# A change to a kernel

A Trainium2 kernel in raw Bass. Each change is traced through the code before it is run; then its result is given, and at the end why.

## The inputs

From the reference program:

~~~python
D_MODEL = 1024
BATCH = 1
SEQ = 256
DEPTH = 1
GRID_W = 64
CTX_LEN = 256
MLA_HEADS = 8
MLA_NOPE = 64
MLA_ROPE = 32
MLA_QK = MLA_NOPE + MLA_ROPE
MLA_V = 64
Q_LORA = 384
KV_LORA = 256
NA_HEADS = 8
NA_DIM = 64
NA_WIN_H = 8
NA_WIN_W = 16
MIX_WIDTH = MLA_HEADS * MLA_V + NA_HEADS * NA_DIM
Q_COLS = Q_LORA + NA_HEADS * NA_DIM
KV_COLS = KV_LORA + MLA_ROPE + 2 * NA_HEADS * NA_DIM
N_GROUPS = 4
EXPERTS_PER_GROUP = 4
N_EXPERTS = N_GROUPS * EXPERTS_PER_GROUP
TOP_K_IN_GROUP = 2
D_EXPERT = 512
Q_BLOCK = 128
ROPE_THETA = 10000.0
NORM_EPS = 1e-6
MASK_VALUE = -1e30
CHUNK = 64
D_MIX = D_MODEL
HEAD_DIM = 64
N_HEADS_A = 8
N_HEADS_B = 8
D_A = N_HEADS_A * HEAD_DIM
D_B = N_HEADS_B * HEAD_DIM
SG_BLOCK = 128
D_FF = 2816
CONV_W = 3
EPS = 1e-6
D_IN = 2 * D_A + 3 * D_B + N_HEADS_B
_drawn_inputs = setup_inputs
def setup_inputs(seed=0):
    out = dict(first_inputs(seed))
    for name, value in second_inputs(seed + 1).items():
        if name != "x":
            out[name + "_2"] = value
    return out
def setup_inputs(seed=0):
    import zlib
    import numpy as np
    out = dict(_drawn_inputs(seed))
    spreads = {}
    factors = {'b_mod': 2.728,
     'norm_attn_g': 8.0,
     'norm_ffn_g': 4.956,
     'q_a_norm_g': 8.0,
     'kv_a_norm_g': 8.0,
     'na_rel_bias': 4.467,
     'b_router_group': 8.0,
     'b_router_expert': 8.0,
     'norm_mix_g_2': 3.508,
     'sg_ln_g_2': 7.938,
     'norm_ffn_g_2': 11.191,
     'b_conv_2': 22.955,
     'norm_final_g_2': 21.554,
     'sg_b_2': 3.254}
    for name, (base, spread) in spreads.items():
        noise = np.random.default_rng([zlib.crc32(name.encode()), seed]).standard_normal(out[name].shape)
        drawn = base * np.exp(spread * noise) if base else spread * noise
        out[name] = __import__('jax').numpy.asarray(drawn.astype(out[name].dtype))
    for name, factor in factors.items():
        out[name] = (out[name] * factor).astype(out[name].dtype)
    return out
~~~

## The kernel

This version passes the check below. Parts that the changes do not touch are left out, as marked.

~~~python
from contextlib import ExitStack
import concourse.bass as bass
from concourse import mybir
P = 128
T = 256
D = 1024
KD = D // P
NT = T // P
H = 8
HD = 64
QK = 96
NOPE, ROPE = 64, 32
QL, KVL = 384, 256
# ... lines 14 to 18 left out
EPS = 1e-6
# ... lines 20 to 25 left out
SLOTS = 6
SLOT = 4096
# ... lines 28 to 34 stand in the diff
L_IN2 = L_MOE + 3 * NE
L_OUT2 = L_IN2 + 5
L_UP = L_OUT2 + 2
N_UP = NP // 2
L_DOWN = L_UP + N_UP
N_DOWN = (NP + 3) // 4
# ... lines 41 to 47 stand in the diff
        return (3, 4, 5, 2, 3,  4, 5)[n - L_IN2]
    if n < L_DOWN:
        return 2 + (n - L_UP) % 2
    return (4, 5, 3, 2, 4, 5)[n - L_DOWN]
def last_in_slot(n):
    before = [m for m in range(n) if slot_of(m) == slot_of(n)]
    return before[-1] if before else None
def landed_count(n):
    first = L_IN2 if n >= L_IN2 else 0
    return 16 * sum(1 for m in range(first, n + 1) if slot_of(m) == slot_of(n))
def columns(widths):
    at, out = 0, {}
    for name, w in widths:
        out[name] = at
        at += w
    return out, at
VEC, NVEC = columns([("c", 16), ("b_mod", 48), ("g_attn", 8), ("g_ffn", 8), ("g_qa", 3), ("g_kva", 2),
# ... lines 65 to 83 stand in the diff
BANK2 = [0, 1, 2, 3, 5, 4, 0, 1, 4, 5, 0, 6, 4, 5, 6, 7, 6, 7, 6, 7]
SG_BANK = (2, 3)
# ... lines 86 to 89 left out
def chunks(prod, loads, narrow):
    out = []
    for n, (kind, i, _e) in enumerate(prod):
        if kind in narrow:
            first, cols = narrow[kind]
            out.append((loads[kind], 0, KD, first + i * cols, cols, n))
        elif kind in loads and i == 0:
# ... lines 97 to 99 left out
CHUNK1 = chunks(PROD, {"ql": L_QL, "kvl": L_KVL, "naq": L_NAQ, "nak": L_NAK, "nav": L_NAV},
# ... lines 101 to 112 left out
def copied(prod, n):
    e = prod[n][2]
    return e, sum(1 for p in prod[:n + 1] if p[2] == e)
# ... lines 116 to 126 left out
def block_pair_kernel(nc, xT_d, ctxT_d, vec_d, row_d, con_d, w_mod, w_in, w_uq, w_ukv, bias_d, w_out,
                      wr_d, w_gate, w_up, w_down, w_in2, wf_d, sgw_d, w_out2, w_up2, w_down2, gfin_d, out_d):
    with ExitStack() as ctx:
        def sb(name, shape):
            return ctx.enter_context(nc.sbuf_tensor(name, shape, F32))
        def sem(name):
            return ctx.enter_context(nc.semaphore(name))
        banks = [ctx.enter_context(nc.psum_tensor(f"banks{i}", [P, 2, 512], F32)) for i in range(4)]
        bank = [banks[i // 2][:, i % 2, :] for i in range(8)]
        with ExitStack() as first:
            def sb_first(name, shape):
                return first.enter_context(nc.sbuf_tensor(name, shape, F32))
            ring = sb_first("ring", [P, SLOTS, SLOT])
# ... lines 140 to 142 left out
            arena = sb_first("arena", [P, 9216])
        with ExitStack() as early:
            def sb_early(name, shape):
                return early.enter_context(nc.sbuf_tensor(name, shape, F32R))
# ... lines 147 to 150 left out
        def sb_r(name, shape):
            return ctx.enter_context(nc.sbuf_tensor(name, shape, F32R))
# ... lines 153 to 160 left out
        xT = sb("xT", [P, KD, T])
        att = sb("att", [P, 4, 512])
        con = sb("con", [P, NCON])
# ... lines 164 to 166 left out
        rstd = sb("rstd", [P, 512])
# ... lines 168 to 172 left out
        mod = sb("mod", [P, 48, 2])
        A1 = sb("A1", [P, KD, 2])
# ... lines 175 to 183 left out
        ctxT = osb[:, :, :].rearrange("p a (b t) -> p (a b) t", t=T)
        hT = arena[:, 0:4096].rearrange("p (k t) -> p k t", t=2 * T)
# ... lines 186 to 193 left out
        modp = mixT[:, :, :].rearrange("p a t -> p (a t)")
# ... lines 195 to 205 left out
        naq = arena[:, 4096:5120].rearrange("p (i t) -> p i t", t=T)
        nak = arena[:, 5120:7168].rearrange("p (i t) -> p i t", t=2 * T)
        nav = arena[:, 7168:9216].rearrange("p (j n) -> p j n", n=512)
# ... lines 209 to 221 left out
        kr = mixT[:, 4:6, :].rearrange("p a t -> p (a t)")
# ... lines 223 to 227 left out
        ident = con[:, CON["ident"]:CON["ident"] + P]
        tri = con[:, CON["tri"]:CON["tri"] + P]
        upper = con[:, CON["upper"]:CON["upper"] + P]
        upper_ones = con[:, CON["upper"]:CON["upper"] + 2 * P]
        ones = con[:, CON["ones"]:CON["ones"] + P]
        namask = con[:, CON["namask"]:CON["namask"] + 64]
        same, turn, rot = (con[:, CON[name]:CON[name] + P] for name in ("same", "turn", "rot"))
        cos, sin = (con[:, CON[name]:CON[name] + T] for name in ("cos", "sin"))
# ... lines 236 to 242 stand in the diff
            return big[:, 3072 + 512 * (h % 2):3584 + 512 * (h % 2)].rearrange("p (j t) -> p j t", t=T)
        def chunk_src(chunk, c):
            load, k, nk, col, cols, _ = chunk[c]
# ... lines 246 to 248 left out
        def chunk_part(part, chunk, c):
            _, _, nk, _, cols, _ = chunk[c]
# ... lines 251 to 256 left out
        def down_half_of(d, half):
            at = (2 * (d % 2) + half) * D
# ... lines 259 to 262 left out
        def v_(name, i, n=1):
            return vec[:, VEC[name] + i:VEC[name] + i + n]
# ... lines 265 to 267 left out
        mod_streamed, mod_copied, mod_picked = sem("mod_streamed"), sem("mod_copied"), sem("mod_picked")
        mod_first = sem("mod_first")
        in_x, in_ctx, in_vec, in_con, in_row = sem("in_x"), sem("in_ctx"), sem("in_vec"), sem("in_con"), sem("in_row")
# ... lines 271 to 277 stand in the diff
        normed = sem("normed")
        in_rest, inv2 = sem("in_rest"), sem("inv2")
        in_wf, f_part, f_copied = sem("in_wf"), sem("f_part"), sem("f_copied")
        spread, y_made = sem("spread"), sem("y_made")
        shifted, shifted_lo = sem("shifted"), sem("shifted_lo")
        chunk_hi, chunk_lo = [sem(f"chunk_hi{i}") for i in range(2)], [sem(f"chunk_lo{i}") for i in range(2)]
        strip_read = sem("strip_read")
        prod_ready, prod_a, prod_d = sem("prod_ready"), sem("prod_a"), sem("prod_d")
        lat_sq, lat_ss, lat_var, lat_std, lat_done = (sem("lat_sq"), sem("lat_ss"), sem("lat_var"),
                                                      sem("lat_std"), sem("lat_done"))
# ... lines 288 to 318 left out
        out_done = sem("out_done")
# ... lines 320 to 327 stand in the diff
                return chunk_lo[0], max(c for c in range(len(CHUNK1)) if CHUNK1[c][0] == n) + 1
            if n < L_MOD2:
                return prod_ready, product(PROD, *{L_UQ: ("uq", 3), L_UKV: ("vm", 3)}[n])
# ... lines 331 to 335 left out
                return chunk_lo[1], max(c for c in range(len(CHUNK2)) if CHUNK2[c][0] == n) + 1
# ... lines 337 to 342 stand in the diff
        def yacc(m):
# ... lines 344 to 351 left out
        NORM_STEP, SUMMED, NORMED, SQUARED = [0, 2, 3, 4], [0, None, 2, 3], [0, None, 16, 24], [None, None, 0, 8]
        TAIL = 4
# ... lines 354 to 359 stand in the diff
            def issue(n, src, cols=SLOT):
# ... lines 361 to 379 stand in the diff
            issue(L_NAV, *w_in_part("nav"))
            issue(L_UQ, w_uq, 3 * 768)
            issue(L_UKV, w_ukv, 2 * 1024)
# ... lines 383 to 386 left out
            def expert_loads(i, before=None):
                for j in range(6):
                    n = L_MOE + j
                    if before is None:
                        sp.wait_ge(*((proj_out, KD) if slot_of(n) < 3 else through(last_in_slot(n))))
                    else:
                        sp.wait_ge(used, before + (j + 1))
                    src = (w_gate, w_up, w_down)[j // 2][i * 2 + j % 2]
                    sp.dma_start(ring[:, slot_of(n), :], src).then_inc(landed[slot_of(n)], 16)
# ... lines 396 to 398 left out
            sp.wait_ge(turns_ready, 1)
# ... lines 400 to 404 left out
            for n in range(5):
                if n < 4:
                    sp.wait_ge(used, more * 48 + (43, 44, 45, 48)[n])
# ... lines 408 to 412 left out
            with sp.Fori(0, (N_UP - 1) // 2 - 1) as i:
                for e in range(2):
                    sp.wait_ge(wide_lo, i * 8 + (4 * e + 4))
                    sp.dma_start(ring[:, slot_of(L_UP + e), :], w_up2[i * 2 + (2 + e)]
                                 ).then_inc(landed2[slot_of(L_UP + e)], 16)
# ... lines 418 to 421 left out
            for q in range(NT):
                for half in range(2):
                    cols = slice(half * 512, (half + 1) * 512)
                    sp.wait_ge(row_out, 2 * q + half + 1)
                    sp.dma_start(out_d[q * P:(q + 1) * P, cols], outtok[:, q, cols]).then_inc(out_done, 16)
# ... lines 427 to 432 stand in the diff
            pool.wait_ge(kr_done, 1)
# ... lines 434 to 459 left out
            pool.wait_ge(prod2_a, copied(PROD2, at2("nck", 3))[1])
# ... lines 461 to 466 left out
            pool.dma_start(g_row, gfin_d.broadcast_to([P, D])).then_inc(in_gfin, 16)
        @block.scalar
        def _(act):
            steps = [0]
            def link(ins):
                steps[0] += 1
                ins.then_inc(astep, 1)
                act.wait_ge(astep, steps[0])
            act.dma_start(vec[:, :], vec_d).then_inc(in_vec, 16)
            act.dma_start(con[:, 0:CON_FIRST], con_d[:, 0:CON_FIRST]).then_inc(in_con, 16)
            act.wait_ge(in_vec, 16)
            act.wait_ge(mod_first, 2)
# ... lines 479 to 508 stand in the diff
                act.wait_ge(prod_ready, n + 1)
                scale = 1.0
                if kind == "ql":
# ... lines 512 to 525 left out
                elif kind == "kn":
                    nc.scalar.activation(kT[nope_rows(0), 2 * i, :], src[nope_rows(0), :], ACT.Copy)
                    dst, src = kT[nope_rows(1), 2 * i + 1, :], src[nope_rows(1), :]
# ... lines 529 to 539 stand in the diff
                    nc.scalar.activation(rq, rq, ACT.Sqrt).then_inc(lat_std, 1)
                    nc.scalar.activation(rkv, rkv, ACT.Sqrt).then_inc(lat_std, 1)
                for c in chunks_after(CHUNK1, n):
# ... lines 543 to 557 left out
            def pair_copies(s):
                q = PAIRS[s][2]
                for e in range(2):
# ... lines 561 to 563 left out
                    nc.scalar.activation(ptT1[:, e, :, q * P:(q + 1) * P],
                                         bank[4 + e].rearrange("p (j t) -> p j t", t=P), ACT.Copy).then_inc(A["pt"], 1)
            for s in range(LAST + 2):
# ... lines 567 to 574 left out
                if s == 13:
                    act.wait_ge(mod_streamed, N_MOD)
                    nc.scalar.activation(modp2, bank[7], ACT.Copy).then_inc(mod_copied, 1)
# ... lines 578 to 752 left out
            for k in range(KD):
                act.wait_ge(normed, NORMED[3] + k + 1)
                nc.scalar.activation(h2_hi[:, k, :], h2[:, k, :], ACT.Copy).then_inc(h2_hi_done, 1)
            for half in range(2):
                up_hi(1, half)
            def pair(i, j, first=False, last=False):
# ... lines 759 to 771 left out
                for g in range(2):
                    at = i * 4 + (j + 22 * g)
                    nc.scalar.activation(yconv[:, b, g, :], bank[j % 4][:, g * T:(g + 1) * T], ACT.Identity,
                                         bias=vec[:, bass.ds(at + VEC["b_conv"], 1)],
                                         scale=vec[:, bass.ds(at + (VEC["w_conv"] + 88), 1)]).then_inc(conv0, 1)
# ... lines 777 to 791 left out
            for q in range(NT):
# ... lines 793 to 797 left out
                nc.scalar.activation(rs[:, 4 + q:5 + q], rs[:, 4 + q:5 + q], ACT.Sqrt).then_inc(row_std, 1)
# ... lines 799 to 805 stand in the diff
                arrive(n)
                w = slot(n, KD)
                for k in range(KD):
                    g = 32 * (k % 4)
                    last = nc.tensor.matmul(bank[b][g:g + 32, :], cs[:, k, C_AT - row:C_AT - row + 32], w[:, k, :],
                                            start=(first and k < 4), stop=(final and k >= 4), skip_group_check=True)
                last.then_inc(mod_streamed, 1)
# ... lines 813 to 844 stand in the diff
                last.then_inc(lat_ss, 1)
                for k in range(2):
                    last = nc.tensor.matmul(bank[5][:, :], ones, attf[:, 768 + 512 * k:1280 + 512 * k],
# ... lines 848 to 860 stand in the diff
                                                start=(part is w_hi and x is x_hi and k == 0),
                                                stop=(x is x_lo and k == KD - 1))
                return last
# ... lines 864 to 875 left out
            def strip_product(stage, chunk, cs_, dst, x_hi, x_lo, release=None, ks=range(KD)):
                for k in ks:
                    c = cs_[k // 2]
                    if k % 2 == 0:
                        pe.wait_ge(chunk_hi[stage], c + 1)
                        pe.wait_ge(chunk_lo[stage], c + 1)
# ... lines 882 to 885 left out
                    last = nc.tensor.matmul(dst, x_lo[:, k, :], chunk_part(w_hi, chunk, c)[:, k % 2, :],
                                            start=False, stop=(k == KD - 1))
# ... lines 888 to 894 stand in the diff
                bank_free(PROD, n, prod_a, prod_d)
                dst = bank[n % 4]
                if kind in loads and i == 0:
                    arrive(loads[kind])
# ... lines 899 to 911 stand in the diff
                elif kind in ("uq", "ur"):
# ... lines 913 to 916 left out
                    at = (i if kind == "uq" else 4 + i) * P
# ... lines 918 to 925 left out
                elif kind == "vm":
                    w = ring[:, slot_of(L_UKV), 0:2048].rearrange("p (k n) -> p k n", k=2)
                    for k in range(2):
# ... lines 929 to 935 stand in the diff
                elif kind == "rotq":
                    pe.wait_ge(prod_a, copied(PROD, UQ_FIRST)[1])
                    pe.wait_ge(prod_d, copied(PROD, UQ_FIRST + 1)[1])
# ... lines 939 to 979 left out
            pe.wait_ge(prod_a, total(PROD, "A"))
            pe.wait_ge(prod_d, total(PROD, "D"))
# ... lines 982 to 1004 left out
            def pair_values(i):
# ... lines 1006 to 1009 left out
                for j in range(4):
                    for e in range(2):
                        last = nc.tensor.matmul(bank[6][HD * e:HD * (e + 1), 0:T],
                                                v[:, j, (2 * hp + e) * HD:(2 * hp + e + 1) * HD], ptT1[:, e, j, :],
# ... lines 1014 to 1020 stand in the diff
                last.then_inc(mod_picked, 1)
            def out_part(stage, chunk, c, m, ks):
                high, low = chunk_part(w_hi, chunk, c + m), chunk_part(w_lo, chunk, c + m)
# ... lines 1024 to 1029 left out
            def out_split(stage, c, m):
                pe.wait_ge(chunk_hi[stage], c + m + 1)
                pe.wait_ge(chunk_lo[stage], c + m + 1)
# ... lines 1033 to 1036 left out
            def turn_x(k):
                pe.wait_ge(resid, k + 1)
                for q in range(NT):
                    last = nc.tensor.matmul(xtok(q, k // 4)[:, (k % 4) * P:(k % 4 + 1) * P], xT[:, k, q * P:(q + 1) * P],
                                            ident, is_transpose=True, start=(k % 4 == 0), stop=(k % 4 == 3),
# ... lines 1042 to 1433 left out
        def _(dve):
            steps = [0]
            def link(ins):
                steps[0] += 1
                ins.then_inc(vstep, 1)
                dve.wait_ge(vstep, steps[0])
            V = nc.vector
            def bc(ap, axis, shape):
                return ap.unsqueeze(axis).broadcast_to(shape)
            def low_part(dst, src, high):
                return V.tensor_tensor(dst, src, high.bitcast(F32), ALU.subtract)
            def chunk_to_lo(stage, chunk, c):
                dve.wait_ge(chunk_hi[stage], c + 1)
                low_part(chunk_part(w_lo, chunk, c), chunk_src(chunk, c), chunk_part(w_hi, chunk, c)
                         ).then_inc(chunk_lo[stage], 1)
# ... lines 1449 to 1451 left out
            dve.wait_ge(in_vec, 16)
            V.tensor_tensor(g_sq[:, :, 1], v_("g_final", 0, 8), v_("g_final", 0, 8), ALU.mult).then_inc(mod_first, 1)
            V.scalar_tensor_tensor(g_both[:, :], v_("g_final", 0, 8), D ** 0.5, v_("g_mix2", 0, 8), ALU.mult, ALU.mult
                                   ).then_inc(mod_first, 1)
            dve.wait_ge(sumsq, SUMMED[0] + 1)
# ... lines 1457 to 1491 stand in the diff
                dve.wait_ge(prod_ready, n + 1)
                if kind == "ql":
# ... lines 1494 to 1496 left out
                elif kind == "kr":
                    link(V.tensor_copy(tiny[:, 14:16], bank[4][:, T:T + 2]))
                    for half in range(2):
                        at = slice(half * T, (half + 1) * T)
# ... lines 1501 to 1515 left out
                        ins = V.tensor_copy(kT[nope_rows(e), 2 * i + e, :], src[nope_rows(e), :])
# ... lines 1517 to 1522 stand in the diff
                    ins = V.tensor_tensor(rtmp[:, 0, :], src[:, 0:T], sin, ALU.mult)
                elif kind == "rotq":
                    ins = V.tensor_tensor(rtmp, src[:, :].rearrange("p (r t) -> p r t", t=T), bc(sin, 1, [P, 2, T]), ALU.mult)
                ins.then_inc(prod_d, 1)
                if kind == "rotk":
                    dve.wait_ge(prod_d, copied(PROD, n)[1])
                    V.tensor_tensor(kr[:, 0:T], kr[:, 0:T], rtmp[:, 0, :], ALU.add).then_inc(kr_done, 1)
                if kind == "rotq":
                    link(V.tensor_tensor(qr, qr, bc(cos, 1, [P, 2, T]), ALU.mult))
                    dve.wait_ge(prod_d, copied(PROD, n)[1])
                    for h in range(4):
# ... lines 1534 to 1539 stand in the diff
                    V.tensor_scalar(rkv, bank[5][:, :], 1.0 / KVL, EPS, ALU.mult, ALU.add).then_inc(lat_var, 1)
# ... lines 1541 to 1547 stand in the diff
                    for k in range(2):
                        V.scalar_tensor_tensor(kvlat[:, k, :], kvlat[:, k, :], v_("g_kva", k), rkv, ALU.mult, ALU.mult
# ... lines 1550 to 1565 left out
            def pair_scale(s):
# ... lines 1567 to 1570 left out
                for e in range(2):
                    at = att[:, 2 * (s % 2) + e, :]
                    V.tensor_scalar(at, at, rinv[:, u + e:u + e + 1], None, ALU.mult).then_inc(A["scaled"], 1)
            def pair_outputs(i):
                dve.wait_ge(A["pv"], i + 1)
                high, src = mix_hi[0][:, i, :], bank[6][:, 0:T]
# ... lines 1577 to 1583 stand in the diff
                link(V.scalar_tensor_tensor(A2[:, :], mod[:, 32:40, 0], 1.0, v_("g_ffn", 0, 8), ALU.add, ALU.mult))
# ... lines 1585 to 1630 left out
            V.tensor_tensor(wr_x, wr[:, :, :], bc(A2[:, :], 2, [P, KD, 32]), ALU.mult).then_inc(wr_scaled, 1)
# ... lines 1632 to 1906 left out
            for q in range(NT):
# ... lines 1908 to 1913 left out
                for half in range(2):
                    cols = slice(half * 512, (half + 1) * 512)
                    V.scalar_tensor_tensor(outtok[:, q, cols], ytok(q, half)[:, :], rs[:, 4 + q:5 + q], g_row[:, cols],
                                           ALU.mult, ALU.mult).then_inc(row_out, 1)
def kernel(**inputs):
# ... lines 1919 to 1937 left out
    con = _np.zeros((P, NCON), _np.float32)
# ... lines 1939 to 1949 left out
    half = ROPE // 2
    inv = (_np.float32(10000.0) ** (-_np.arange(0, half, 2, dtype=_np.float32) / _np.float32(half))).astype(_np.float32)
    pos = _np.arange(T)
    ang = _np.concatenate([(pos // GRID_W).astype(_np.float32)[:, None] * inv,
                           (pos % GRID_W).astype(_np.float32)[:, None] * inv], axis=1).T
    con[:, CON["cos"]:CON["cos"] + T] = _np.tile(_np.cos(ang), (8, 1))
# ... lines 1956 to 1963 stand in the diff
    dr = k[None] // GRID_W - q[:, None] // GRID_W + 7
    dc = _np.clip(k[None] % GRID_W - q[:, None] % GRID_W + 15, 0, 30)
# ... lines 1966 to 1969 left out
    def by_expert(w):
        return w.reshape(NE, -1, P, w.shape[2]).transpose(0, 2, 1, 3).reshape(NE, P, SLOT)
    def by_rows(w):
# ... lines 1973 to 1979 stand in the diff
    w_uq, w_ukv = a["w_uq"][0], a["w_ukv"][0]
# ... lines 1981 to 1983 left out
    feeds = {
# ... lines 1985 to 1988 left out
        "w_in2": by_columns(a["w_in_2"][0][:, 0:2560]), "wf": _np.concatenate([a["w_in_2"][0][:, 2560:], _np.zeros((D, 24), _np.float32)],
                                                           axis=1).reshape(KD, P, 32).transpose(1, 0, 2),
# ... lines 1991 to 2002 left out
~~~

## The check

Each version is built for the chip and then run in the instruction-level simulator with its race detector on. The run must end, and the outputs must be finite and agree with the reference within bounds. A version can fail by a data race, a semaphore race, a deadlock, NaN or inf, wrong values, a read of memory that it has not written, or a refusal by the build. The simulator fills memory that was never written with NaN and refuses most reads of bytes that still belong to an earlier tile.

## Change 1, to the kernel above

~~~diff
--- before.py
+++ after.py
@@ -28,7 +28,8 @@
 CAP = 64
 NPAIR = NE // 2
 N_MOD = 12
-L_QL, L_KVL, L_NAQ, L_NAK, L_NAV, L_UQ, L_UKV = range(4, 11)
+L_QL, L_MOD, L_NAQ, L_KVL, L_NAK, L_NAV, L_UQ, L_UKV = 0, 1, 5, 6, 7, 8, 9, 10
+MOD_ORDER = (0, 2, 1, 3)
 L_MOD2 = 11
 L_OUT = 19
 L_MOE = 21
@@ -41,7 +42,7 @@
 N_LOADS = L_DOWN + N_DOWN
 def slot_of(n):
     if n < L_MOE:
-        return (3, 4, 5, 2,  3, 4, 5, 3, 4, 5, 3,  4, 5, 3, 4, 5, 3, 4, 5,  3, 4)[n]
+        return (3,  4, 5, 2, 4,  5, 3, 4, 5, 3, 4,  5, 3, 4, 5, 3, 4, 5, 3,  4, 5)[n]
     if n < L_IN2:
         return (3, 4, 5, 0, 1, 2)[(n - L_MOE) % 6]
     if n < L_UP:
@@ -65,19 +66,19 @@
                      ("g_final", 8), ("g_mix2", 8), ("g_ffn2", 8), ("b_conv", 44), ("w_conv", 132),
                      ("sg_b", 8)])
 ROW, NROW = columns([("b_router", 20), ("f_bias", 8), ("sg_ln", 512)])
-CON, NCON = columns([("upper", 128), ("ones", 128), ("pick", 2), ("pick8", 8), ("pick20", 20), ("ident", 128), ("tri", 128),
+CON, NCON = columns([("upper", 128), ("ones", 128), ("pick4", 4), ("pick8", 8), ("pick20", 20), ("ident", 128), ("tri", 128),
                      ("namask", 64), ("same", 128), ("turn", 128), ("rot", 128), ("cos", T), ("sin", T), ("desc", 4),
                      ("iota", 64)])
 CON_FIRST = CON["ident"]
-PROD = ([("ql", i, "AD"[i % 2]) for i in range(3)] + [("kvl", 0, "D"), ("kvl", 1, "A"), ("kr", 0, "D")]
-        + [("naq", i, "AD"[i % 2]) for i in range(4)]
+PROD = ([("ql", i, "AD"[i % 2]) for i in range(3)] + [("naq", i, "AD"[i % 2]) for i in range(4)]
+        + [("kvl", 0, "D"), ("kvl", 1, "A"), ("kr", 0, "D")]
         + [("nak", i, "AD"[i % 2]) for i in range(4)] + [("krs", 0, "D"), ("rotk", 0, "D")]
         + [("nav", i, "AD"[i % 2]) for i in range(4)]
         + [("ur", 0, "A"), ("ur", 1, "D"), ("uq", 0, "A"), ("uq", 1, "D"), ("rotq", 0, "D"), ("uq", 2, "A"),
            ("uq", 3, "A"), ("kn", 0, "A"), ("kn", 1, "D"), ("kn", 2, "A"), ("kn", 3, "D")]
         + [("vm", i, "AD"[i % 2]) for i in range(4)])
-N_BEFORE_LAT = 10
-W_IN = {"ql": (0, QL), "kvl": (QL, 288), "naq": (QL + 288, 512), "nak": (QL + 800, 512), "nav": (QL + 1312, 512)}
+N_BEFORE_LAT = 12
+W_IN = {"ql": (0, QL), "naq": (QL, 512), "kvl": (QL + 512, 288), "nak": (QL + 800, 512), "nav": (QL + 1312, 512)}
 PROD2 = ([("va", i, "A") for i in range(2)] + [("u", i, "A") for i in range(2)] + [("q", 0, "A"), ("f", 0, "D"),
          ("k", 0, "A"), ("cq", 0, "D")] + [("nck", i, "A") for i in range(4)] + [("q", 1, "A"), ("k", 1, "A")]
          + [("v", i, "A") for i in range(2)] + [(kind, i, "A") for i in range(2, 4) for kind in ("q", "k")])
@@ -236,7 +237,7 @@
         iota = con[:, CON["iota"]:CON["iota"] + CAP]
         pick20 = con[:, CON["pick20"]:CON["pick20"] + 20]
         pick8 = con[:, CON["pick8"]:CON["pick8"] + 8]
-        pick = con[:, CON["pick"]:CON["pick"] + 2]
+        pick4 = con[:, CON["pick4"]:CON["pick4"] + 4]
         desc = con[:, CON["desc"]:CON["desc"] + 4]
         ptT1 = osb[:, :, :].rearrange("p e (j t) -> p e j t", t=T)
         def ptT(h):
@@ -271,7 +272,7 @@
         in_sg, in_bias = sem("in_sg"), sem("in_bias")
         silu_c = sem("silu_c")
         vstep, astep = sem("vstep"), sem("astep")
-        squares, squared = [sem("squares0")], sem("squared")
+        x_sq, ctx_sq, squared = sem("x_sq"), sem("ctx_sq"), sem("squared")
         sumsq = sem("sumsq")
         var = sem("var")
         std = sem("std")
@@ -320,8 +321,8 @@
         def through(n):
             def product(prod, kind, i):
                 return [p[:2] for p in prod].index((kind, i)) + 1
-            if n < 4:
-                return mod_streamed, n + 1
+            if L_MOD <= n < L_MOD + 4:
+                return mod_streamed, n - L_MOD + 1
             if n == L_KVL:
                 return prod_ready, product(PROD, "kr", 0)
             if n < L_UQ:
@@ -337,6 +338,8 @@
             if n < L_UP:
                 return chunk_lo[1], OUT2 + 4 * (n - L_OUT2 + 1)
             return wide_lo, 4 * (n - L_UP + 1)
+        def home(n):
+            return arena[:, 4096:8192] if n == L_MOD + 2 else ring[:, slot_of(n), :]
         block = ctx.enter_context(nc.Block())
         def xtok(q, half):
             return bank[4 + 2 * q + half]
@@ -354,6 +357,7 @@
         def ytok(q, half):
             return bank[4 + 2 * q + half]
         NAV_DONE = [p[:2] for p in PROD].index(("nav", 3)) + 1
+        KVL_FIRST = [p[:2] for p in PROD].index(("kvl", 0))
         UQ_FIRST = [p[:2] for p in PROD].index(("ur", 0))
         @block.sync
         def _(sp):
@@ -361,19 +365,19 @@
                 prev = last_in_slot(n)
                 if prev is not None and not L_MOE <= prev < L_IN2:
                     sp.wait_ge(*through(prev))
-                sp.dma_start(ring[:, slot_of(n), 0:cols], src).then_inc(
+                sp.dma_start(home(n)[:, 0:cols], src).then_inc(
                     (landed2 if n >= L_IN2 else landed)[slot_of(n)], 16)
             def w_in_part(name):
                 first, width = W_IN[name]
                 return w_in[:, KD * first:KD * (first + width)], KD * width
             sp.dma_start(xT[:, :, :], xT_d).then_inc(in_x, 16)
+            issue(L_QL, *w_in_part("ql"))
             for n in range(4):
-                issue(n, w_mod[n])
+                issue(L_MOD + n, w_mod[MOD_ORDER[n]])
             sp.dma_start(ctxT, ctxT_d).then_inc(in_ctx, 16)
-            issue(L_QL, *w_in_part("ql"))
+            issue(L_NAQ, *w_in_part("naq"))
             issue(L_KVL, *w_in_part("kvl"))
             sp.dma_start(con[:, CON_FIRST:NCON], con_d[:, CON_FIRST:NCON]).then_inc(in_rest, 16)
-            issue(L_NAQ, *w_in_part("naq"))
             sp.dma_start(row[:, :], row_d.broadcast_to([P, NROW])).then_inc(in_row, 16)
             sp.dma_start(wr[:, :, :], wr_d).then_inc(in_row, 16)
             issue(L_NAK, *w_in_part("nak"))
@@ -427,6 +431,10 @@
             sp.wait_ge(out_done, 16 * 2 * NT)
         @block.gpsimd
         def _(pool):
+            for n in (4, 2, 1):
+                pool.wait_ge(ctx_sq, {4: 1, 2: 2, 1: 3}[n])
+                nc.gpsimd.tensor_tensor(hT[:, 0:n, T:2 * T], hT[:, 0:n, T:2 * T], hT[:, n:2 * n, T:2 * T], ALU.add
+                                        ).then_inc(ctx_sq, 1)
             def rope_rows(h):
                 return slice(32 * rope_group(h), 32 * rope_group(h) + 32)
             pool.wait_ge(shifted_lo, 2 * KD)
@@ -479,30 +487,32 @@
             nc.scalar.activation(cs[:, :, C_AT:C_AT + 2], vec[:, 0:16].rearrange("p (k c) -> p k c", c=2), ACT.Silu
                                  ).then_inc(silu_c, 1)
             act.wait_ge(in_x, 16)
-            nc.scalar.activation(hT[:, :, 0:T], xT[:, :, :], ACT.Square).then_inc(squares[0], 1)
+            nc.scalar.activation(hT[:, :, 0:T], xT[:, :, :], ACT.Square).then_inc(x_sq, 1)
             act.wait_ge(var, NORM_STEP[0] + 1)
             nc.scalar.activation(rstd[:, 0:T], rstd[:, 0:T], ACT.Sqrt).then_inc(std, 1)
-            for half in range(4):
-                act.wait_ge(mod_streamed, half + 1)
-                nc.scalar.activation(modp[:, half * 512:(half + 1) * 512], bank[half][:, :], ACT.Copy
-                                     ).then_inc(mod_copied, 1)
             def chunk_to_hi(stage, chunk, c):
                 load = chunk[c][0]
                 if c == 0 or chunk[c - 1][0] != load:
                     act.wait_ge((landed2 if load >= L_IN2 else landed)[slot_of(load)], landed_count(load))
                 nc.scalar.activation(chunk_part(w_hi, chunk, c), chunk_src(chunk, c), ACT.Copy
                                      ).then_inc(chunk_hi[stage], 1)
-            for c in range(3):
-                chunk_to_hi(0, CHUNK1, c)
-            for s in range(2):
-                if s == 1:
-                    chunk_to_hi(0, CHUNK1, 3)
-                    act.wait_ge(var, NORM_STEP[0] + 2)
-                    nc.scalar.activation(rstd[:, T:2 * T], rstd[:, T:2 * T], ACT.Sqrt).then_inc(std, 1)
-                for k in range(KD):
+            def mod_copy(half):
+                act.wait_ge(mod_streamed, 2 * half + 2)
+                nc.scalar.activation(modp[:, half * 512:(half + 1) * 512], bank[4 + half], ACT.Copy).then_inc(mod_copied, 1)
+            def shift(s, ks):
+                for k in ks:
                     act.wait_ge(normed, NORMED[0] + KD * s + k + 1)
                     nc.scalar.activation(hT_hi[:, k, s * T:(s + 1) * T], hT[:, k, s * T:(s + 1) * T], ACT.Identity,
                                          bias=mod[:, k, s:s + 1]).then_inc(shifted, 1)
+            for c in range(3):
+                chunk_to_hi(0, CHUNK1, c)
+            mod_copy(0)
+            shift(0, range(4))
+            mod_copy(1)
+            act.wait_ge(in_ctx, 16)
+            nc.scalar.activation(hT[:, :, T:2 * T], ctxT, ACT.Square).then_inc(ctx_sq, 1)
+            shift(0, range(4, KD))
+            chunk_to_hi(0, CHUNK1, 3)
             def out_of_psum(n):
                 kind, i, e = PROD[n]
                 src = bank[n % 4]
@@ -529,11 +539,15 @@
                 elif kind == "vm":
                     dst, src = vm[:, i, :], src[:, :]
                 nc.scalar.activation(dst, src, ACT.Copy, scale=scale).then_inc(prod_a, 1)
-            done = 0
             for n, (kind, i, e) in enumerate(PROD):
-                if n == 5:
-                    act.wait_ge(prod_d, copied(PROD, 3)[1])
-                    act.wait_ge(prod_a, copied(PROD, 4)[1])
+                if n == 2:
+                    act.wait_ge(var, NORM_STEP[0] + 2)
+                    nc.scalar.activation(rstd[:, T:2 * T], rstd[:, T:2 * T], ACT.Sqrt).then_inc(std, 1)
+                if n == 3:
+                    shift(1, range(KD))
+                if n == KVL_FIRST + 2:
+                    act.wait_ge(prod_d, copied(PROD, KVL_FIRST)[1])
+                    act.wait_ge(prod_a, copied(PROD, KVL_FIRST + 1)[1])
                     nc.scalar.activation(attf[:, 0:1792], lat[:, :], ACT.Square).then_inc(lat_sq, 1)
                 if n == N_BEFORE_LAT:
                     act.wait_ge(lat_var, 2)
@@ -799,7 +813,7 @@
         @block.tensor
         def _(pe):
             def slot(n, k):
-                return ring[:, slot_of(n), 0:SLOT // k * k].rearrange("p (k n) -> p k n", k=k)
+                return home(n)[:, 0:SLOT // k * k].rearrange("p (k n) -> p k n", k=k)
             def arrive(n):
                 pe.wait_ge((landed2 if n >= L_IN2 else landed)[slot_of(n)], landed_count(n))
             def mod_stream(n, b, row=0, first=True, final=True):
@@ -813,32 +827,17 @@
             def mod_pick(half):
                 pe.wait_ge(mod_copied, half + 1)
                 for t in range(4):
-                    c = 8 * half + 2 * t
-                    last = nc.tensor.matmul(bank[6][:, c:c + 2], modp[:, (4 * half + t) * P:(4 * half + t + 1) * P], pick,
+                    at = 16 * half + 4 * t
+                    last = nc.tensor.matmul(bank[6][:, at:at + 4], modp[:, (4 * half + t) * P:(4 * half + t + 1) * P], pick4,
                                             start=True, stop=True)
                 last.then_inc(mod_picked, 1)
-            pe.wait_ge(silu_c, 1)
-            def square_sum(part):
-                pe.wait_ge(squares[0], part + 1)
-                at = slice(part * T, (part + 1) * T)
-                for k in range(KD):
-                    last = nc.tensor.matmul(bank[7][:, at], ones, hT[:, k, at], start=(k == 0), stop=(k == KD - 1))
-                last.then_inc(sumsq, 1)
-            for half in range(4):
-                mod_stream(half, half)
-                if half == 0:
-                    pe.wait_ge(in_con, 16)
-                    square_sum(0)
-                else:
-                    mod_pick(half - 1)
-            mod_pick(3)
-            square_sum(1)
             def bank_free(prod, n, sa, sd):
                 if n >= 4:
                     e, count = copied(prod, n - 4)
                     pe.wait_ge(sa if e == "A" else sd, count)
             def latent_sums():
                 pe.wait_ge(lat_sq, 1)
+                pe.wait_ge(prod_d, copied(PROD, KVL_FIRST + 2)[1])
                 for k in range(3):
                     last = nc.tensor.matmul(bank[4][:, 0:T], ones, attf[:, k * T:(k + 1) * T],
                                             start=(k == 0), stop=(k == 2))
@@ -848,13 +847,14 @@
                                             start=(k == 0), stop=(k == 1))
                 last.then_inc(lat_ss, 1)
             loads = {"ur": L_UQ, "kn": L_UKV, "vm": L_UKV}
-            def tile_product(stage, chunk, c, dst, x_hi, x_lo, hi_done, lo_done, passes=range(3)):
+            def tile_product(stage, chunk, c, dst, x_hi, x_lo, hi_done, lo_done, passes=range(3),
+                             ks=range(KD)):
                 pe.wait_ge(chunk_hi[stage], c + 1)
                 for n in passes:
                     part, x, done = ((w_hi, x_hi, hi_done), (w_lo, x_hi, None), (w_hi, x_lo, lo_done))[n]
                     if part is w_lo:
                         pe.wait_ge(chunk_lo[stage], c + 1)
-                    for k in range(KD):
+                    for k in ks:
                         if done is not None:
                             pe.wait_ge(done[0], done[1] + k + 1)
                         last = nc.tensor.matmul(dst, chunk_part(part, chunk, c)[:, k, :], x[:, k, :],
@@ -888,7 +888,28 @@
                     if release is not None and k % 2 == 1 and k < KD - 1:
                         last.then_inc(release, 1)
                 return last
+            def latent_q(n, ks):
+                return tile_product(0, CHUNK1, n, bank[n][:, 0:T], hT_hi[:, :, 0:T], hT_lo[:, :, 0:T],
+                                    (shifted, 0) if n == 0 else None, (shifted_lo, 0) if n == 0 else None, ks=ks)
+            pe.wait_ge(silu_c, 1)
+            pe.wait_ge(in_con, 16)
+            pe.wait_ge(x_sq, 1)
+            for k in range(KD):
+                last = nc.tensor.matmul(bank[7][:, 0:T], ones, hT[:, k, 0:T], start=(k == 0), stop=(k == KD - 1))
+            last.then_inc(sumsq, 1)
+            mod_stream(L_MOD, 4, 0, True, False)
+            mod_stream(L_MOD + 1, 4, 2, False, True)
+            mod_pick(0)
+            latent_q(0, range(4))
+            mod_stream(L_MOD + 2, 5, 0, True, False)
+            latent_q(1, range(4))
+            latent_q(2, range(4))
+            mod_stream(L_MOD + 3, 5, 2, False, True)
+            mod_pick(1)
             for n, (kind, i, _e) in enumerate(PROD):
+                if n == 3:
+                    pe.wait_ge(ctx_sq, 4)
+                    nc.tensor.matmul(bank[7][:, T:2 * T], ones, hT[:, 0, T:2 * T], start=True, stop=True).then_inc(sumsq, 1)
                 if n == N_BEFORE_LAT:
                     pe.wait_ge(in_rest, 16)
                     latent_sums()
@@ -899,13 +920,14 @@
                 if kind == "kr":
                     arrive(L_KVL)
                     last = rope_keys(dst, bank[4][:, T:T + 2])
-                elif kind in ("ql", "kvl", "naq", "nak"):
+                elif kind == "ql":
+                    last = latent_q(n, range(4, KD))
+                elif kind in ("kvl", "naq", "nak"):
                     c = chunks_of(CHUNK1, n)[0]
-                    cols = T if kind in ("ql", "naq") else 2 * T
-                    first = {0: 0, 3: KD}.get(n)
+                    cols = T if kind == "naq" else 2 * T
+                    first = n == KVL_FIRST
                     last = tile_product(0, CHUNK1, c, dst[:, 0:cols], hT_hi[:, :, 0:cols], hT_lo[:, :, 0:cols],
-                                        None if first is None else (shifted, first),
-                                        None if first is None else (shifted_lo, first))
+                                        (shifted, KD) if first else None, (shifted_lo, KD) if first else None)
                 elif kind == "nav":
                     last = strip_product(0, CHUNK1, chunks_of(CHUNK1, NAV_DONE - 1), dst[:, :],
                                          hT_hi[:, :, i * P:(i + 1) * P], hT_lo[:, :, i * P:(i + 1) * P])
@@ -929,7 +951,7 @@
                         last = nc.tensor.matmul(dst[:, :], kvlat[:, k, i * P:(i + 1) * P], w[:, k, 512:1024],
                                                 start=(k == 0), stop=(k == 1))
                 elif kind == "krs":
-                    pe.wait_ge(prod_d, copied(PROD, 5)[1])
+                    pe.wait_ge(prod_d, copied(PROD, KVL_FIRST + 2)[1])
                     last = nc.tensor.matmul(dst[:, :], same, kr_parts, start=True, stop=True)
                 elif kind == "rotk":
                     last = nc.tensor.matmul(dst[:, 0:T], turn, kr_parts[:, 0:T], start=True, stop=True)
@@ -1014,7 +1036,7 @@
                                                 start=(j == 0), stop=(j == 3))
                 last.then_inc(A["pv"], 1)
             def picks():
-                pe.wait_ge(mod_copied, 5)
+                pe.wait_ge(mod_copied, 3)
                 for t in range(4):
                     last = nc.tensor.matmul(bank[7][:, 8 * t:8 * t + 8], modp2[:, t * P:(t + 1) * P], pick8,
                                             start=True, stop=True)
@@ -1457,35 +1479,33 @@
             V.tensor_scalar(rstd[:, 0:T], bank[7][:, 0:T], 1.0 / D, EPS, ALU.mult, ALU.add).then_inc(var, 1)
             dve.wait_ge(std, NORM_STEP[0] + 1)
             link(V.reciprocal(rstd[:, 0:T], rstd[:, 0:T]))
-            dve.wait_ge(in_ctx, 16)
-            V.tensor_tensor(hT[:, :, T:2 * T], ctxT, ctxT, ALU.mult).then_inc(squares[0], 1)
-            dve.wait_ge(mod_picked, 4)
-            dve.wait_ge(in_vec, 16)
-            link(V.tensor_tensor(mod[:, 0:16, :], bank[6][:, 0:32].rearrange("p (n c) -> p n c", c=2),
-                                 bc(v_("b_mod", 0, 16), 2, [P, 16, 2]), ALU.add))
-            link(V.scalar_tensor_tensor(A1[:, :, :], mod[:, 8:16, :], 1.0, bc(v_("g_attn", 0, 8), 2, [P, 8, 2]),
-                                        ALU.add, ALU.mult))
-            for s in range(2):
-                if s == 1:
-                    dve.wait_ge(sumsq, SUMMED[0] + 2)
-                    V.tensor_scalar(rstd[:, T:2 * T], bank[7][:, T:2 * T], 1.0 / D, EPS, ALU.mult, ALU.add
-                                    ).then_inc(var, 1)
-                    chunk_to_lo(0, CHUNK1, 3)
-                    dve.wait_ge(std, NORM_STEP[0] + 2)
-                    link(V.reciprocal(rstd[:, T:2 * T], rstd[:, T:2 * T]))
-                for k in range(KD):
-                    src = (xT, ctxT)[s][:, k, :]
-                    V.scalar_tensor_tensor(hT[:, k, s * T:(s + 1) * T], src, A1[:, k, s:s + 1],
+            for c in range(3):
+                chunk_to_lo(0, CHUNK1, c)
+            def modulation(half):
+                def block(t):
+                    return t.rearrange("p (i u) c -> p i u c", i=2)[:, :, 4 * half:4 * half + 4, :]
+                dve.wait_ge(mod_picked, half + 1)
+                link(V.tensor_tensor(block(mod[:, 0:16, :]),
+                                     bank[6][:, 16 * half:16 * half + 16].rearrange("p (t i c) -> p i t c", t=4, i=2),
+                                     block(bc(v_("b_mod", 0, 16), 2, [P, 16, 2])), ALU.add))
+                ks = slice(4 * half, 4 * half + 4)
+                link(V.scalar_tensor_tensor(A1[:, ks, :], mod[:, 8 + 4 * half:12 + 4 * half, :], 1.0,
+                                            bc(v_("g_attn", 4 * half, 4), 2, [P, 4, 2]), ALU.add, ALU.mult))
+            def scaled_by_norm(s, ks):
+                for k in ks:
+                    V.scalar_tensor_tensor(hT[:, k, s * T:(s + 1) * T], (xT, ctxT)[s][:, k, :], A1[:, k, s:s + 1],
                                            rstd[:, s * T:(s + 1) * T], ALU.mult, ALU.mult).then_inc(normed, 1)
-                if s == 0:
-                    for c in range(3):
-                        chunk_to_lo(0, CHUNK1, c)
-                for k in range(KD):
+            def shifted_low(s, ks):
+                for k in ks:
                     dve.wait_ge(shifted, KD * s + k + 1)
                     V.scalar_tensor_tensor(hT_lo[:, k, s * T:(s + 1) * T], hT[:, k, s * T:(s + 1) * T],
                                            mod[:, k, s:s + 1], hT_hi[:, k, s * T:(s + 1) * T].bitcast(F32),
                                            ALU.add, ALU.subtract).then_inc(shifted_lo, 1)
-            dve.wait_ge(in_rest, 16)
+            for half in range(2):
+                modulation(half)
+                scaled_by_norm(0, range(4 * half, 4 * half + 4))
+                shifted_low(0, range(4 * half, 4 * half + 4))
+            chunk_to_lo(0, CHUNK1, 3)
             def out_of_psum(n):
                 kind, i, e = PROD[n]
                 src = bank[n % 4]
@@ -1517,6 +1537,7 @@
                 elif kind == "vm":
                     ins = V.tensor_copy(vm[:, i, :], src[:, :])
                 elif kind == "krs":
+                    dve.wait_ge(in_rest, 16)
                     V.tensor_tensor(kr[:, 0:T], src[:, 0:T], cos, ALU.mult)
                     ins = V.tensor_copy(kr[:, T:2 * T], src[:, T:2 * T])
                 elif kind == "rotk":
@@ -1534,6 +1555,16 @@
                         rows = slice(32 * rope_group(h), 32 * rope_group(h) + 32)
                         V.tensor_tensor(qT[rows, h:H:4, :], qr[rows], rtmp[rows], ALU.add)
             for n, (kind, i, e) in enumerate(PROD):
+                if n == 2:
+                    dve.wait_ge(sumsq, SUMMED[0] + 2)
+                    V.tensor_scalar(rstd[:, T:2 * T], bank[7][:, T:2 * T], 1.0 / D, EPS, ALU.mult, ALU.add
+                                    ).then_inc(var, 1)
+                if n == 3:
+                    dve.wait_ge(std, NORM_STEP[0] + 2)
+                    link(V.reciprocal(rstd[:, T:2 * T], rstd[:, T:2 * T]))
+                    scaled_by_norm(1, range(KD))
+                if n == 4:
+                    shifted_low(1, range(KD))
                 if n == N_BEFORE_LAT:
                     dve.wait_ge(lat_ss, 2)
                     V.tensor_scalar(rq, bank[4][:, 0:T], 1.0 / QL, EPS, ALU.mult, ALU.add).then_inc(lat_var, 1)
@@ -1541,7 +1572,7 @@
                     dve.wait_ge(lat_std, 2)
                     link(V.reciprocal(rq, rq))
                     link(V.reciprocal(rkv, rkv))
-                    dve.wait_ge(prod_a, copied(PROD, 4)[1])
+                    dve.wait_ge(prod_a, copied(PROD, KVL_FIRST + 1)[1])
                     for k in range(3):
                         V.scalar_tensor_tensor(qlat[:, k, :], qlat[:, k, :], v_("g_qa", k), rq, ALU.mult, ALU.mult
                                                ).then_inc(lat_done, 1)
@@ -1577,7 +1608,7 @@
                 link(V.tensor_copy(high, src))
                 low_part(mix_lo[0][:, i, :], src, high).then_inc(A["out"], 1)
             def rest_of_mod():
-                dve.wait_ge(mod_picked, 5)
+                dve.wait_ge(mod_picked, 3)
                 link(V.tensor_tensor(mod[:, 16:48, 0].rearrange("p (c t) -> p t c", t=4),
                                      bank[7][:, 0:32].rearrange("p (t c) -> p t c", t=4),
                                      v_("b_mod", 16, 32).rearrange("p (c t) -> p t c", t=4), ALU.add))
@@ -1956,8 +1987,7 @@
     con[:, CON["sin"]:CON["sin"] + T] = _np.tile(_np.sin(ang), (8, 1))
     con[:, CON["desc"]:CON["desc"] + 4] = [4.0, 3.0, 2.0, 1.0]
     con[:, CON["iota"]:CON["iota"] + CAP] = 1 + _np.arange(CAP)
-    con[:, CON["pick"]] = i[:, 0] % 32 == 0
-    con[:, CON["pick"] + 1] = i[:, 0] % 32 == 1
+    con[:, CON["pick4"]:CON["pick4"] + 4] = i % 32 == _np.arange(4)
     con[:, CON["pick8"]:CON["pick8"] + 8] = i % 32 == 2 * _np.arange(8)
     con[:, CON["pick20"]:CON["pick20"] + 20] = i % 32 == _np.arange(20)
     q, k = _np.arange(T), _np.arange(T)
@@ -1973,7 +2003,7 @@
         return w.reshape(-1, P, w.shape[1]).transpose(1, 0, 2).reshape(P, -1)
     w_in = a["w_in"][0]
     w_in = _np.concatenate([by_rows(w_in[:, at:at + width]) for at, width in
-                            ((0, QL), (896, 288), (384, 512), (1184, 512), (1696, 512))], axis=1)
+                            ((0, QL), (384, 512), (896, 288), (1184, 512), (1696, 512))], axis=1)
     w_up2 = a["w_up_2"][0].reshape(KD, P, 2, N_UP, 2 * P).transpose(3, 1, 0, 2, 4).reshape(N_UP, P, SLOT)
     def columns_of(w, heads, first, n):
         return [w[:, h * (w.shape[1] // H) + first:h * (w.shape[1] // H) + first + n] for h in heads]
~~~

### Trace

1. Diff inventory.
- Loads are renumbered: QL=0, MOD=1..4, NAQ=5, KVL=6, NAK=7, NAV=8, UQ=9, UKV=10. `MOD_ORDER` and `slot_of` change.
- `pick` (2 columns) becomes `pick4`. PROD moves naq ahead of kvl, `N_BEFORE_LAT` becomes 12, and `W_IN` is reordered.
- `squares` becomes `x_sq` and `ctx_sq`. `through`, `home` and `KVL_FIRST` change or are added; SP issue order changes.
- Pool: three adds on `hT`.
- ACT: `mod_copy` from banks 4/5, `shift`, and context steps inside the PROD loop.
- PE: mod streams in banks 4/5, `pick4` into bank 6, ql products in two halves, context sum in bank 7.
- DVE: `modulation` by halves, context work at n=2,3,4, and the `in_rest` wait moved to krs.
- The counts 5 become 3. The host changes the pick columns and `w_in` order.

2. Slots. The tuple has 1+4+6+8+2=21 entries. Slot 3: 0,6,9,12,15,18. Slot 4: 1,4,7,10,13,16,19. Slot 5: 2,5,8,11,14,17,20. Slot 2: only 3. Load 4 waits `through(1)` = mod_streamed 1. Load 5 waits mod_streamed 2. Load 6 waits `through(0)` = chunk_lo 3, after both high and low copies of ql. Load 7 waits mod_streamed 4. Load 8 waits for all naq low chunks. Load 9 waits prod_ready for kr, which reads the raw KVL slot. `landed_count(4)`=32 and `landed_count(5)`=32, matching two landings each.

3. Does load 3 collide at its new home? Arena 4096:8192 covers naq, nak and half of nav; `hT` ends at 4096. PE reads it in `mod_stream(L_MOD + 2)`. The first overwriter is the naq copy at n=3, behind `act.wait_ge(prod_ready, n + 1)`, which PE raises after that stream. `arrive(3)` waits landed[2]≥16, the same semaphore `issue` increments.

4. Modulation values. Load 1 is w_mod[0] at row 0, load 2 is w_mod[2] at row 2: shift 0..3 and scale 0..3. The first stream starts the four quadrants of bank 4 for k<4 with `first`; the second has first=False and adds. `pick4` sends rows 0..3 of each quadrant to columns 16*half+4t+(0..3), i.e. (i,c) pairs. `"p (t i c) -> p i t c"` gives [P,2,4,2]; `block(mod[:, 0:16, :])` gives i step 16, u step 2, c step 1, also [P,2,4,2]. The host's `i % 32 == arange(4)` broadcasts to [P,4]. `A1[:, ks]` takes scale 8+4*half.. . The values agree.

5. Is that tensor_tensor legal? The PSUM input has steps (2,4,1) and the bias (8,1,0): three free dimensions each. The Trainium skill's DVE scalar-operands page describes the two-tensor layout as three 3-D patterns, and the SBUF page counts partitions apart from the step/count pairs. Three free dimensions fit, with one PSUM input.

6. Startup waits. PE: silu_c, in_con, x_sq, sumsq=1. DVE: var 1; ACT: std 1; DVE: reciprocal. ACT makes high chunks 0..2 (landed[3]≥16), DVE the lows. PE streams loads 1,2, mod_streamed=2; ACT `mod_copy(0)`, mod_copied=1; PE `mod_pick(0)`; DVE `modulation(0)`, normed 4; ACT shifted 4; DVE shifted_lo 4. PE `latent_q(0, range(4))` needs only those. PE then streams load 3, does ql 1 and 2, and streams load 4. ACT `mod_copy(1)` waits mod_streamed 4, reachable without further ACT work. `mod_pick(1)` leads to DVE normed 8. No cycle here.

7. Can `mod_pick(1)` write bank 6 while DVE reads it? It waits mod_copied 2, which ACT gives only after `shift(0, range(4))`, hence after normed 4, hence after the linked read of columns 0:16. It cannot. Banks 4 and 5 are read by ACT before mod_picked advances, and PE touches them again only at kr and the latent sums.

8. Split accumulation. k=0 of the high/high pass starts banks 0,1,2. The second call has ks 4..7, so start is false throughout and k=7 of the low-x pass stops. Between the halves PE writes only banks 5 and 6. The PSUM page says `first_mm` clears only its own bank and written quadrants, so the partial sums survive. `x is x_hi` holds because the tuple carries the same object. The `latent_q(0)` waits are shifted 1..4, then 5..8.

9. Context sum. ACT waits in_ctx, squares into `hT[:, :, T:2T]`, ctx_sq=1. Pool: wait 1, add 4..7 to 0..3, 2; wait 2, add 2..3 to 0..1, 3; wait 3, add 1 to 0, 4. The waits between Pool instructions also meet the GPSIMD page's cross-core warning. PE waits 4 and multiplies by `ones` into bank 7 T:2T. DVE read columns 0:T earlier, before normed, which PE has waited on through shifted. Operands are SBUF fp32.

10. Interleaving in PROD. PE reaches n=3 after ql products that need no ACT or DVE output from the loop, so sumsq=2 comes. DVE n=2: var 2. ACT n=2: std 2. DVE n=3: reciprocal, normed 9..16; this overwrites `hT` only after sumsq 2 closed the PE read. ACT n=3: shifted 9..16. DVE n=4: shifted_lo 9..16. PE n=3 uses chunk 3; n=4 uses chunk 4, which the loop supplies after early products (lines of `chunks_after` left out). `kvl` at n=7 waits 9..16 on both semaphores. The DVE's removed in_ctx wait is covered through ACT, Pool, PE and sumsq 2.

11. Are ql copies at n=0..2 able to overwrite `ctxT` in `osb`, which is now still live until DVE n=3? The definition of `lat` stands in left-out lines, so no fault can be read there. `modp` now spans only 0:1024 and its last read, `mod_pick(1)`, precedes the first prod_ready.

12. Latent part. kvl n=7,8 use banks 3,0; kr n=9 uses bank 1 plus bank 4 T:T+2, as the old residues did. Might `latent_sums` hit bank 4 while DVE reads it? The added `pe.wait_ge(prod_d, copied(PROD, KVL_FIRST + 2)[1])` closes that. lat_sq at n=9 waits both kvl copies; n=12 is after it. bank_free at n=4 needs prod_a 1, at n=5 prod_d 1: both available.

13. Was the old DVE `in_rest` wait needed earlier? The first printed use of cos is krs, n=14, with the wait in front. rotk and rotq follow. PE waits in_rest at n=12 before `same` and `turn`. The kr body is partly left out.

14. Totals: mod_copied 2+1=3, mod_picked 2+1=3, mod_streamed 4+8=12=N_MOD. The host order (0,QL),(384,512),(896,288) agrees with `W_IN` 0, 384, 896. `con` grows 8 bytes per partition.

15. Weighing. No printed line yields a race, cycle or wrong value. The riskiest new access is load 3 in the arena, closed by `act.wait_ge(prod_ready, n + 1)` before naq. The residual doubt is the unseen placement of `lat` and the early tensors. The forecast is a pass.

Verdict before the run: it passes the check (chance of passing: 82 in 100).

### Result

The version passed the check. It also gave the right result on a Trainium2 chip.

## Why change 1 passed

A near version failed with a data race:

~~~text
PsumBankConflict: PSUM bank conflict (core 0): PE WRITE(banks2) and the earlier DVE READ(banks2) both use PSUM bank 4, partitions 0-31, and nothing orders them: the earlier instruction is DVE instruction #63 and engine PE is only synchronized with DVE instructions through #61.
Prior Instruction I-5006 : DVE TensorCopy wait:S[prod_ready]>=10 out=[dt.float32@tiny_set+14:[[16, 128], [1, 2]]] in=[dt.float32@banks2_set+256:[[1024, 128], [1, 2]]]  update:S[vstep]++1
[cut]
~~~

From that version to this one:

~~~diff
--- before.py
+++ after.py
@@ -838,4 +838,5 @@
             def latent_sums():
                 pe.wait_ge(lat_sq, 1)
+                pe.wait_ge(prod_d, copied(PROD, KVL_FIRST + 2)[1])
                 for k in range(3):
                     last = nc.tensor.matmul(bank[4][:, 0:T], ones, attf[:, k * T:(k + 1) * T],
@@ -1036,5 +1037,5 @@
                 last.then_inc(A["pv"], 1)
             def picks():
-                pe.wait_ge(mod_copied, 5)
+                pe.wait_ge(mod_copied, 3)
                 for t in range(4):
                     last = nc.tensor.matmul(bank[7][:, 8 * t:8 * t + 8], modp2[:, t * P:(t + 1) * P], pick8,
@@ -1608,5 +1609,5 @@
                 low_part(mix_lo[0][:, i, :], src, high).then_inc(A["out"], 1)
             def rest_of_mod():
-                dve.wait_ge(mod_picked, 5)
+                dve.wait_ge(mod_picked, 3)
                 link(V.tensor_tensor(mod[:, 16:48, 0].rearrange("p (c t) -> p t c", t=4),
                                      bank[7][:, 0:32].rearrange("p (t c) -> p t c", t=4),
~~~

The easiest place to break is PSUM bank 4. The `kr` product leaves `bank[4][:, T:T + 2]` there, DVE copies it into `tiny[:, 14:16]`, and `latent_sums` then writes `bank[4][:, 0:T]`. The columns are disjoint, but the PSUM page requires engines to be kept apart by bank and quadrant.

In the old order `kr` was n=5 and `N_BEFORE_LAT` was 10, so `bank_free` at n=9 had already waited for the `kr` copies. Now `kr` is n=9 and the sums come before n=12. By then `bank_free` at n=11 has waited only for n=7, prod_d 4. ACT's `lat_sq` also waits only for the two `kvl` copies. The `kr` copy is prod_d 5, and `bank_free` would ask for it only at n=13.

The near version lacked `pe.wait_ge(prod_d, copied(PROD, KVL_FIRST + 2)[1])`. Its message names that pair: PE writing bank 4 against the DVE TensorCopy to `tiny_set+14`, with PE synchronised through #61 and the read at #63. The added wait asks for 5, which follows that copy on DVE.

The other two differing lines keep counts reachable. The printed increments of `mod_copied` and `mod_picked` come to 3 each, so the near version's waits for 5 would likely have hung later (not run).

The trace in hindsight. Step 12 decided it: it asked about bank 4 and quoted the added wait, though without showing that `bank_free` reaches only prod_d 4 there. Step 14 closed the counts of 3.

Step 7 is false in "PE touches them again only at kr and the latent sums": `pair_copies` later reads `bank[4 + e]`, and `xtok` places PE transposes in banks 4 and up. Step 8 is false in "Between the halves PE writes only banks 5 and 6": between the halves of ql 0, PE also writes banks 1 and 2. Neither changes a conclusion.

Step 15 ranked load 3 in the arena as riskiest; the near run points to bank 4. Steps 10, 11 and 13 rested partly on left-out lines. The pass settles the doubt over `ctxT` and `lat` for the simulator, and the chip's result was right too.

To carry over. When products are reordered around a shared PSUM bank, recount which earlier copy the bank-reuse waits actually cover before each write to that bank, including copies of other columns. When a stage's increments are merged, recount every later absolute wait on that semaphore.
